# A change to a kernel

A Trainium2 kernel in Tile. Each change is traced through the code before it is run; then its result is given, and at the end why.

## The inputs

From the reference program:

~~~python
D_MODEL = 1024
BATCH = 1
SEQ = 1024
DEPTH = 1
D_MIX = 2 * D_MODEL
ATTN_WIDTH = D_MIX // 2
SB_HEAD_DIM = 64
SB_HEADS = ATTN_WIDTH // SB_HEAD_DIM
SB_BLOCK = 128
SSD_WIDTH = D_MIX - ATTN_WIDTH
SSD_HEAD_DIM = 64
SSD_HEADS = SSD_WIDTH // SSD_HEAD_DIM
SSD_GROUPS = 2
SSD_STATE = 128
SSD_CONV_K = 4
SSD_CHUNK = 128
SSD_CONV_CH = SSD_WIDTH + 2 * SSD_GROUPS * SSD_STATE
IN_SPLITS = (ATTN_WIDTH, ATTN_WIDTH, ATTN_WIDTH, SSD_WIDTH, SSD_WIDTH,
             SSD_GROUPS * SSD_STATE, SSD_GROUPS * SSD_STATE, SSD_HEADS)
D_IN = sum(IN_SPLITS)
MEM_LEN = 256
XA_HEADS = 4
XA_HEAD_DIM = D_MODEL // XA_HEADS
D_FF = 2816
EPS = 1e-6
kernel_name = "hybrid_sb_ssd_macaron_layer"
_drawn_inputs = setup_inputs
def setup_inputs(seed: int = 0) -> dict:
    key = jax.random.key(seed)
    ks = iter(jax.random.split(key, 40))
    def w(shape, fan_in):
        return jax.random.normal(next(ks), (DEPTH,) + shape, jnp.float32) * fan_in ** -0.5
    def gain(n):
        return 1.0 + 0.02 * jax.random.normal(next(ks), (DEPTH, n), jnp.float32)
    x = jax.random.normal(next(ks), (BATCH, SEQ, D_MODEL), jnp.float32)
    mem = jax.random.normal(next(ks), (BATCH, MEM_LEN, D_MODEL), jnp.float32)
    dt0 = jnp.exp(jax.random.uniform(next(ks), (DEPTH, SSD_HEADS), jnp.float32,
                                     math.log(1e-3), math.log(1e-1)))
    dt_bias = dt0 + jnp.log(-jnp.expm1(-dt0))
    a_log = jnp.log(jax.random.uniform(next(ks), (DEPTH, SSD_HEADS), jnp.float32, 1.0, 16.0))
    return {
        "x": x, "mem": mem,
        "ffn1_pre_g": gain(D_MODEL),
        "ffn1_w_gu": w((D_MODEL, 2 * D_FF), D_MODEL),
        "ffn1_w_down": w((D_FF, D_MODEL), D_FF),
        "ffn1_post_g": gain(D_MODEL),
        "mix_pre_g": gain(D_MODEL),
        "w_in": w((D_MODEL, D_IN), D_MODEL),
        "conv_w": w((SSD_CONV_K, SSD_CONV_CH), SSD_CONV_K),
        "conv_b": 0.02 * jax.random.normal(next(ks), (DEPTH, SSD_CONV_CH), jnp.float32),
        "dt_bias": dt_bias,
        "a_log": a_log,
        "d_skip": 1.0 + 0.1 * jax.random.normal(next(ks), (DEPTH, SSD_HEADS), jnp.float32),
        "ssd_norm_g": gain(SSD_WIDTH),
        "attn_norm_g": gain(ATTN_WIDTH),
        "w_out": w((D_MIX, D_MODEL), D_MIX),
        "mix_post_g": gain(D_MODEL),
        "xa_pre_g": gain(D_MODEL),
        "mem_g": gain(D_MODEL),
        "xa_wq": w((D_MODEL, D_MODEL), D_MODEL),
        "xa_wkv": w((D_MODEL, 2 * D_MODEL), D_MODEL),
        "xa_wo": w((D_MODEL, D_MODEL), D_MODEL),
        "xa_post_g": gain(D_MODEL),
        "ffn2_pre_g": gain(D_MODEL),
        "ffn2_w_gu": w((D_MODEL, 2 * D_FF), D_MODEL),
        "ffn2_w_down": w((D_FF, D_MODEL), D_FF),
        "ffn2_post_g": gain(D_MODEL),
    }
def setup_inputs(seed=0):
    import zlib
    import numpy as np
    out = dict(_drawn_inputs(seed))
    spreads = {}
    factors = {'ffn1_pre_g': 3.666,
     'ffn1_post_g': 5.249,
     'mix_pre_g': 3.197,
     'conv_b': 3.94,
     'ssd_norm_g': 5.686,
     'attn_norm_g': 5.826,
     'mix_post_g': 4.117,
     'xa_pre_g': 4.922,
     'mem_g': 3.336,
     'xa_post_g': 17.598,
     'ffn2_pre_g': 30.755,
     'ffn2_post_g': 45.034,
     'd_skip': 8.0}
    for name, (base, spread) in spreads.items():
        noise = np.random.default_rng([zlib.crc32(name.encode()), seed]).standard_normal(out[name].shape)
        drawn = base * np.exp(spread * noise) if base else spread * noise
        out[name] = __import__('jax').numpy.asarray(drawn.astype(out[name].dtype))
    for name, factor in factors.items():
        out[name] = (out[name] * factor).astype(out[name].dtype)
    return out
~~~

## The kernel

This version passes the check below. Parts that the changes do not touch are left out, as marked.

~~~python
from contextlib import ExitStack, contextmanager
import numpy as np
import concourse.bacc as bacc
import concourse.bass as bass
import concourse.tile as tile
from concourse import mybir
from concourse.bass_utils import run_bass_kernel_spmd
F32 = mybir.dt.float32
F32R = mybir.dt.float32r
BF16 = mybir.dt.bfloat16
AF = mybir.ActivationFunctionType
ALU = mybir.AluOpType
AX = mybir.AxisListType
PSUM = bass.MemoryType.PSUM
P = 128
S = 1024
H = 512
KT = 8
D_MODEL = 1024
NFF = 22
MEM = 256
EPS = 1e-6
BIG = 131072.0
PARAMS = [
# ... lines 25 to 29 left out
PCOL = {}
# ... lines 31 to 34 left out
NPAR = _c
NOSYNC = mybir.DependencyInfo(mybir.DependencyClass.NoSync, mybir.DependencyReason.DATA)
class Kern:
    def __init__(self, nc, tc, ap):
        self.nc, self.tc, self.ap = nc, tc, ap
        self.uid = 0
        self.clock = 0.0
        self.prev = None
        self.floating = None
        self.pins = []
        self.later = []
        self.inlater = False
    def nm(self, base):
        self.uid += 1
        return f"{base}_{self.uid}"
    def t(self, pool, shape, dt, tag, bufs=None):
        kw = {} if bufs is None else {"bufs": bufs}
        return pool.tile(shape, dt, tag=tag, name=self.nm(tag), **kw)
    @contextmanager
    def pools(self, tag, left, right):
        with ExitStack() as st:
            def pool(n, **kw):
                return st.enter_context(
                    self.tc.tile_pool(name=self.nm(tag + n), bufs=1, reuse_waits="tile", **kw)
                )
            yield [pool(n) for n in left] + [pool(n, side="right") for n in right] + [pool("ps", space=PSUM)]
    def par(self, name, i=0, n=1):
        c, _ = PCOL[name]
        return self.params[:, c + i : c + i + n]
    def _after(self, ins, prev):
        self.tc.add_manual_dep(ins, prev.name, NOSYNC, reason="order on TensorE")
# ... lines 66 to 81 left out
    def kp(self, inst):
        if self.inlater:
            self.tc.keep_in_program_order(inst)
    def run_later(self, upto):
        self.inlater = True
        self.later.sort(key=lambda x: x[0])
        while self.later and self.later[0][0] <= upto:
            self.later.pop(0)[1]()
        self.inlater = False
    def mm(self, out, lhsT, rhs, start, stop):
        n = 1
        for d in out.shape[1:]:
            n *= d
        dt = rhs.dtype
        cost = n * 0.422 * (4 if dt == F32 else 1)
        if dt == F32R and n < 256:
            cost = 213.0
        self._pe(self.nc.tensor.matmul(out, lhsT, rhs, start=start, stop=stop), cost)
    def tr(self, out, src, ident=None):
        self._pe(self.nc.tensor.transpose(out, src, self.ident if ident is None else ident), 109.0)
    @contextmanager
    def pinned(self, at):
        self.floating = []
        yield
        if self.floating:
            self.pins.append((at, self.floating[0]))
        self.floating = None
    @staticmethod
    def run_all(gen):
        for _ in gen:
            pass
    def merge(self, a, ta, b, tb):
        ca = cb = 0.0
        live = [True, True]
        while live[0] or live[1]:
            i = 0 if live[0] and (not live[1] or ca * tb <= cb * ta) else 1
            t0 = self.clock
            try:
                next((a, b)[i])
            except StopIteration:
                live[i] = False
            d = self.clock - t0
            if i == 0:
                ca += d
            else:
                cb += d
    def wtile(self, src, gain):
        nc = self.nc
        raw = self.t(self.wp, [P, KT, P], F32, "wraw", bufs=2)
        nc.sync.dma_start(out=raw, in_=src)
        if gain is not None:
            nc.gpsimd.tensor_tensor(
                out=raw, in0=raw, in1=gain.unsqueeze(2).to_broadcast([P, KT, P]), op=ALU.mult
            )
        hi = self.t(self.wp, [P, KT, P], F32R, "whi", bufs=3)
        lo = self.t(self.wp, [P, KT, P], F32R, "wlo", bufs=3)
        self.split(hi, lo, raw)
        return hi, lo
    def wstream(self, srcs, ahead=1):
        q = []
        srcs = list(srcs)
        while srcs or q:
            while srcs and len(q) <= ahead:
                q.append(self.wtile(*srcs.pop(0)))
            yield q.pop(0)
    def split(self, hi, lo, src, eng=None):
        self.kp(self.nc.scalar.copy(hi, src))
        self.kp(
            (eng or self.nc.vector).tensor_tensor(out=lo, in0=src, in1=hi.bitcast(F32), op=ALU.subtract)
        )
    def mm3(self, ps, pairs, first=True, last=True):
        n = len(pairs)
        for i, (wh, wl, xh, xl) in enumerate(pairs):
            self.mm(ps, wh, xh, first and i == 0, False)
            self.mm(ps, wh, xl, False, False)
            self.mm(ps, wl, xh, False, last and i == n - 1)
    def proj(self, w, hh):
        wh, wl = w
        ps = self.t(self.mmp, [P, H], F32, "mm")
        for k in range(KT):
            self.mm3(
                ps, [(wh[:, k, :], wl[:, k, :], self.XH[hh][k], self.XL[hh][k])], k == 0, k == KT - 1
            )
            yield
        return ps
    def kvproj(self, w, mh, ml):
        wh, wl = w
        ps = self.t(self.mmp, [P, H], F32, "mm")[:, 0:MEM]
        for k in range(KT):
            self.mm3(
                ps, [(wh[:, k, :], wl[:, k, :], mh[k // 4][:, k % 4, :], ml[k // 4][:, k % 4, :])],
                k == 0, k == KT - 1,
            )
            if k % 2 == 1:
                yield
        return ps
    def proj_now(self, w, hh):
        g = self.proj(w, hh)
        while True:
            try:
                next(g)
            except StopIteration as e:
                return e.value
    def rms_cols(self, groups, c, ones=None, r2=None):
        nc = self.nc
        ps = self.t(self.msp, [P, H], F32, "ms", bufs=1)
        nb = 0
        for accs in groups:
            for b in range(accs[0].shape[1] // P):
                for i, acc in enumerate(accs):
                    self.mm(
                        ps[:, nb : nb + 1], acc[:, b * P : (b + 1) * P],
                        (self.ones if ones is None else ones)[: acc.shape[0], 0:1], i == 0, i == len(accs) - 1,
                    )
                nb += 1
        if r2 is not None:
            self.kp(nc.vector.tensor_tensor(out=c, in0=ps[:, 0:nb], in1=r2, op=ALU.mult))
            self.kp(nc.vector.tensor_tensor(out=c, in0=c, in1=r2, op=ALU.mult))
            self.kp(nc.scalar.activation(c, c, AF.Sqrt, bias=self.eps))
        else:
            self.kp(nc.scalar.activation(c, ps[:, 0:nb], AF.Sqrt, bias=self.eps))
        self.kp(nc.vector.reciprocal(c, c))
        if r2 is not None:
            self.kp(nc.vector.tensor_tensor(out=c, in0=c, in1=r2, op=ALU.mult))
    def rms_rows(self, c, r):
        nc = self.nc
        pool, tag = self.msp, "ms"
        nb = c.shape[1]
        dg = self.t(self.tp, [P, 4, P], F32, "dg", bufs=1)
        self.kp(
            nc.vector.tensor_tensor(
                out=dg[:, 0:nb, :], in0=self.ident[:, :].unsqueeze(1).to_broadcast([P, nb, P]),
                in1=c.unsqueeze(2).to_broadcast([P, nb, P]), op=ALU.mult,
            )
        )
        ps = self.t(pool, [P, H], F32, tag, bufs=1)
        self.mm(ps[:, 0 : nb * P], self.one, dg[:, 0:nb, :].rearrange("p a b -> p (a b)"), True, True)
        self.kp(nc.scalar.copy(r, ps[:, 0 : nb * P]))
    def sumsq(self, accs, i, src):
        nc = self.nc
        if i < 2:
            self.kp(nc.scalar.square(accs[i], src))
        else:
            sq = self.t(self.tp, [P, H], F32, f"sq{i % 2}")[:, 0 : src.shape[-1]]
            self.kp(nc.scalar.square(sq, src))
            eng = nc.gpsimd if i % 2 else nc.vector
            self.kp(eng.tensor_tensor(out=accs[i % 2], in0=accs[i % 2], in1=sq, op=ALU.add))
    def new_accs(self, n=H):
        return [self.t(self.fp, [P, H], F32, f"acc{i}")[:, 0:n] for i in range(2)]
    def xl(self, hh, dt):
        return self.t(self.xp, [P, H], dt, f"xl{hh}", bufs=KT + 1)
    def resid(self, hh, step, start=0):
        def one(d):
            XH, XL = self.XH[hh][d].bitcast(F32), self.XL[hh][d].bitcast(F32)
            self.XL[hh][d] = self.xl(hh, F32)
            self.kp(self.nc.gpsimd.tensor_tensor(out=self.XL[hh][d], in0=XH, in1=XL, op=ALU.add))
        self.later += [(self.clock + start + step * d, lambda d=d: one(d)) for d in range(KT)]
    def post(self, hh, gname, r2, out=None, step=None, cs=slice(0, H)):
        nc = self.nc
        n = cs.stop - cs.start
        nb = n // P
        accs = self.new_accs(n)
        for d in range(KT):
            self.sumsq(accs, d, self.F[hh][d][:, cs])
        c = self.t(self.tp, [P, 4], F32, "cpost", bufs=2)[:, 0:nb]
        r = self.t(self.fp, [P, H], F32, "rpost", bufs=1)[:, 0:n]
        def cols():
            self.rms_cols([accs], c, r2=None if r2 is None else r2[:, cs.start // P : cs.stop // P])
        def rows():
            self.rms_rows(c, r)
        def apply(d):
            F = self.F[hh][d][:, cs]
# ... lines 254 to 257 left out
            )
            self.kp(nc.vector.tensor_tensor(out=F, in0=F, in1=self.XL[hh][d][:, cs], op=ALU.add))
            if out is not None:
                nc.sync.dma_start(out=out[d, :, hh * H + cs.start : hh * H + cs.stop], in_=F)
                return
            self.XL[hh][d] = self.xl(hh, F32R)
            self.split(self.XH[hh][d], self.XL[hh][d], F, nc.gpsimd if d % 2 == 0 else nc.vector)
        accs2 = []
        def presum(d):
            if d == 0:
                accs2.extend(self.new_accs())
            self.sumsq(accs2, d, self.F[hh][d])
        T0 = self.clock
        if step is None:
            with self.pinned(T0 + 2500):
                cols()
            with self.pinned(T0 + 6000):
                rows()
            for d in range(KT):
                apply(d)
            if out is None:
                for d in range(KT):
                    presum(d)
                self.pre(hh, accs2, T0 + 23000, T0 + 28000)
            return
        t1, t2, t3 = (6000, 11000, 14000) if step > 2500 else (4500, 9000, 11000)
        q = [(t1, cols), (t2, rows)]
        for d in range(KT):
            t = t3 + step * d
            q.append((t, lambda d=d: apply(d)))
            if out is None:
                q.append((t + 800, lambda d=d: presum(d)))
        if out is None:
            c2 = self.t(self.rp, [P, 4], F32, f"cpre{hh}", bufs=2)
            r2_ = self.t(self.rp, [P, H], F32, f"rpre{hh}", bufs=1)
            q.append((t + t1 + 4000, lambda: self.rms_cols([accs2], c2)))
            q.append((t + t2 + 4000, lambda: self.rms_rows(c2[:, :], r2_)))
            self.next_norm = (r2_, c2)
        self.later += [(T0 + t, f) for t, f in q]
    def flush(self, hh):
        self.run_later(float("inf"))
        self.R[hh], self.C[hh] = self.next_norm
    def pre(self, hh, accs, t1, t2):
        c = self.t(self.rp, [P, 4], F32, f"cpre{hh}", bufs=2)
        r = self.t(self.rp, [P, H], F32, f"rpre{hh}", bufs=1)
        with self.pinned(t1):
            self.rms_cols([accs], c)
        with self.pinned(t2):
            self.rms_rows(c[:, :], r)
        self.R[hh], self.C[hh] = r, c
    def rows_of(self, c, tag, pool, bufs=1):
        r = self.t(pool, [P, c.shape[1] * P], F32, tag, bufs=bufs)
        self.rms_rows(c, r)
        return r
    def dtile(self, src):
        raw = self.t(self.dp, [P, 2, 256], F32, "draw", bufs=2)
        self.nc.sync.dma_start(out=raw, in_=src)
        wh = self.t(self.dp, [P, 2, 256], F32R, "dhi", bufs=self.db)
        wl = self.t(self.dp, [P, 2, 256], F32R, "dlo", bufs=self.db)
        self.split(wh, wl, raw)
        return wh, wl
    def down(self, blocks, halves, first, cs=slice(0, H)):
        nc = self.nc
        n = cs.stop - cs.start
        for q in range(4):
            ws = [self.dtile(src[q]) for src, _ in blocks]
            out = [
                (2 * q + dd, hh, slice(dd * P, (dd + 1) * P), self.t(self.dnp, [P, H], F32, "dn", bufs=4)[:, 0:n])
                for dd in range(2) for hh in halves
            ]
            ks = [(i, k) for i in range(len(blocks)) for k in range(2)]
            for j, (i, k) in enumerate(ks):
                for d, hh, c, ps in out:
                    xh, xl = blocks[i][1][(k, hh)]
                    self.mm3(
                        ps, [(ws[i][0][:, k, c], ws[i][1][:, k, c], xh[:, cs], xl[:, cs])], j == 0, j == len(ks) - 1
                    )
                    if j < len(ks) - 1:
                        continue
                    F = self.F[hh][d][:, cs]
                    if first:
                        nc.vector.tensor_copy(F, ps)
                    else:
                        nc.vector.tensor_tensor(out=F, in0=F, in1=ps, op=ALU.add)
    def new_F(self):
        self.F = [[self.t(self.fp, [P, H], F32, f"F{hh}{d}") for d in range(KT)] for hh in range(2)]
    def ffn(self, wgu, wdn, gpre, gpost, out=None, begin=None):
        nc = self.nc
        with self.pools("ff", ["a"], ["f"]) as (sp, fp, dnp):
# ... lines 347 to 349 left out
            NB = NFF // 2
            def gate(ps, hh):
                t = self.t(sp, [P, H], F32, "ft", bufs=2)
                nc.vector.tensor_tensor(out=t, in0=ps, in1=self.R[hh], op=ALU.mult)
                nc.scalar.activation(t, t, AF.Silu)
                return t
            def up(t, ps):
                nc.vector.tensor_tensor(out=t, in0=t, in1=ps, op=ALU.mult)
                hi = self.t(sp, [P, H], F32R, "hhi", bufs=7)
                lo = self.t(sp, [P, H], F32R, "hlo", bufs=7)
                self.split(hi, lo, t, nc.gpsimd)
                return hi, lo
            def one(f, hh, act):
                t = gate(self.proj_now(next(W), hh), hh)
                act[(f, hh)] = up(t, self.proj_now(next(W), hh))
            def both(f, act):
                w = next(W)
                ts = [gate(self.proj_now(w, hh), hh) for hh in range(2)]
                w = next(W)
                for hh in range(2):
                    act[(f, hh)] = up(ts[hh], self.proj_now(w, hh))
            idx = list(range(4 * NB))
            if begin is None:
                idx = [0, 1, 2, 3, 4, 5] + [0, 1, 2, 3, 4, 5] + idx[6:]
            idx += idx[-4:]
            W = [(wgu[i], g) for i in idx]
            act = {}
            if begin is None:
                W = self.wstream(W)
# ... lines 379 to 384 left out
            else:
# ... lines 386 to 395 left out
                W = self.wstream(W[3:])
# ... lines 397 to 430 left out
    def ssd(self):
        nc, ap = self.nc, self.ap
        g = self.par("mix_pre_g", 0, 8)
        with self.pools("ss", ["a"], ["b"]) as (ep, sp, pp):
            def evac(ps, u, hh):
                nc.vector.tensor_tensor(out=u[:, hh * H : (hh + 1) * H], in0=ps, in1=self.R[hh], op=ALU.mult)
            def conv(u, ti, out):
                nc.scalar.activation(
                    out, u, AF.Identity, scale=self.par("conv_w", 4 * ti + 3), bias=self.par("conv_b", ti)
                )
                for k in range(3):
                    o = out[:, 3 - k : S]
                    nc.vector.scalar_tensor_tensor(
                        out=o, in0=u[:, 0 : S - 3 + k], scalar=self.par("conv_w", 4 * ti + k), in1=o,
                        op0=ALU.mult, op1=ALU.add,
                    )
            def silu(tiles):
                for x in tiles:
                    nc.scalar.activation(x, x, AF.Silu)
            def conv_tile(w, ti, tag, bufs):
                u = self.t(ep, [P, S], F32, "u", bufs=2)
                for hh in range(2):
                    evac((yield from self.proj(w, hh)), u, hh)
                out = self.t(sp, [P, S], F32, tag, bufs=bufs)
                conv(u, ti, out)
                return out
            def z_tile(w):
                out = self.t(ep, [P, S], F32, "zs", bufs=3)
                for hh in range(2):
                    evac((yield from self.proj(w, hh)), out, hh)
                return out
            def dt_weights():
                raw = self.t(ep, [P, KT, 16], F32, "dtraw")
                nc.sync.dma_start(out=raw, in_=ap["w_dt"])
                nc.gpsimd.tensor_tensor(
                    out=raw, in0=raw, in1=g.unsqueeze(2).to_broadcast([P, KT, 16]), op=ALU.mult
                )
                w2 = self.t(ep, [P, KT, 32], F32R, "dtw")
                self.split(w2[:, :, 0:16], w2[:, :, 16:32], raw)
                return w2
            def dt_half(w2, dtT, hh):
                ps = self.t(self.mmp, [32, H], F32, "mm")
                for k in range(KT):
                    self.mm(ps, w2[:, k, :], self.XH[hh][k], k == 0, False)
                    self.mm(ps, w2[:, k, :], self.XL[hh][k], False, k == KT - 1)
                nc.vector.tensor_tensor(
                    out=dtT[:, hh * H : (hh + 1) * H], in0=ps, in1=self.R[hh][0:32, :], op=ALU.mult
                )
# ... lines 479 to 540 left out
            def bc(Bt, Ct):
                cbm = self.t(sp, [P, 8, P], F32, "cbm")
                Bl = self.t(sp, [P, 8, P], F32, "Bl")
                for c in range(8):
                    cs = slice(c * P, (c + 1) * P)
                    ps = self.t(pp, [P, 2, P], F32, "seg", bufs=2)
                    self.mm(ps[:, 0, :], Bt[:, cs], Ct[:, cs], True, True)
                    self.tr(ps[:, 1, :], Bt[:, cs])
                    nc.vector.tensor_tensor(out=cbm[:, c, :], in0=ps[:, 0, :], in1=self.tri, op=ALU.mult)
                    nc.scalar.copy(Bl[:, c, :], ps[:, 1, :])
                    yield
                return Ct, cbm, Bl
            def early(qd, c):
# ... lines 554 to 563 left out
                L = self.t(sp, [P, 4, P], F32, "L", bufs=2)
                nc.scalar.activation(L, seg, AF.Relu, scale=-1.0)
                nc.scalar.activation(L, L, AF.Exp, scale=-1.0)
                E = ed = None
                if c > 0:
                    es = self.t(pp, [P, 4, P], F32, "seg", bufs=2)
                    self.mm(es, self.side[rs], rb[rs], True, True)
                    E = self.t(sp, [P, 4, P], F32, "E", bufs=2)
# ... lines 572 to 583 left out
                M = self.t(sp, [P, 4, P], F32, "M", bufs=2)
# ... lines 585 to 643 left out
            def gates():
                while ready and ("z", ready[0]) in env:
                    qd = ready.pop(0)
                    if qd % 2 == 0:
                        if qd == 2:
                            group_norm(0)
                        yacc[:] = [self.t(sp, [P, H], F32, f"yacc{hh}") for hh in range(2)]
                    gate(qd)
# ... lines 652 to 666 left out
            def group_norm(gr):
                c = self.norm_c[gr] = self.t(self.rp, [P, 8], F32, f"cy{gr}")
                self.rms_cols([[y] for y in yacc], c, ones=self.ones512)
# ... lines 670 to 710 left out
            W = self.wstream(
                [(ap["w_ssd"][i], g) for i in range(24)] + [(ap["w_kv"][i], gm) for i in range(8)]
            )
            def fill_some(gen, n):
                for _ in range(n):
                    next(gen)
                    yield
# ... lines 718 to 747 left out
            dt_half(dtw, dtT, 0)
            for i, ti in enumerate((8, 10, 0, 1)):
                evac(self.proj_now(next(W), 1), us[i], 1)
                if i == 0:
# ... lines 752 to 759 left out
            def first():
                env["dt"] = dt_sums(*dt_wide)
                yield
                env["g", 0] = yield from bc(*outs[0:2])
# ... lines 764 to 768 left out
            self.run_all(keys(5, 8))
            group_norm(1)
    def attention(self):
        nc, ap = self.nc, self.ap
        g = self.par("mix_pre_g", 0, 8)
        with self.pools("at", ["o", "a"], []) as (op, sp, pp):
            turn = [0]
            def tr_tile(shape):
                turn[0] = (turn[0] + 1) % 3
                if turn[0]:
                    return self.t(pp, shape, F32, "tr", bufs=2)
                return self.t(self.msp, shape, F32, "ms", bufs=1)
            oacc = self.t(op, [64, S], F32, "oacc")
            gm = self.par("mem_g", 0, 8)
            W = self.wstream(
                [(ap["w_qkv"][i], g) for i in range(24)] + [(ap["w_kv"][8 + i], gm) for i in range(8)]
            )
            heads = {}
            def inproj(p):
                Q = [self.t(sp, [P, S], F32R, "q", bufs=3) for _ in range(2)]
                K = [self.t(sp, [P, S], F32R, "k", bufs=3) for _ in range(2)]
                V = [self.t(sp, [P, 8, P], F32R, "v", bufs=3) for _ in range(2)]
                QL = self.t(sp, [P, S], F32R, "ql", bufs=2)
                heads[p] = (Q, K, V, QL)
                def evac(ps, hh):
                    t = self.t(sp, [P, H], F32, "ev", bufs=2)
                    nc.vector.tensor_tensor(out=t, in0=ps, in1=self.R[hh], op=ALU.mult)
                    return t
                def vtr(hh, t):
                    ps = tr_tile([P, 4, P])
                    for j in range(4):
                        self.tr(ps[:, j, :], t[:, j * P : (j + 1) * P])
                    src = ps[:, :, :].rearrange("p j (a d) -> p a j d", a=2)
                    for a in range(2):
                        self.split(
                            V[a][:, 4 * hh : 4 * hh + 4, 0:64], V[a][:, 4 * hh : 4 * hh + 4, 64:128], src[:, a]
                        )
                def qevac(t, sl):
                    for a in range(2):
                        own = slice(a * 64, a * 64 + 64)
                        for d in range(2):
                            nc.scalar.copy(Q[a][d * 64 : d * 64 + 64, sl], t[own, :])
                        nc.vector.tensor_tensor(
                            out=QL[own, sl], in0=t[own, :], in1=Q[a][own, sl].bitcast(F32), op=ALU.subtract
                        )
                def kevac(t, sl):
                    for a in range(2):
                        own, other = slice(a * 64, a * 64 + 64), slice(64 - a * 64, 128 - a * 64)
                        nc.scalar.copy(K[a][own, sl], t[own, :])
                        nc.vector.tensor_tensor(
                            out=K[a][other, sl], in0=t[own, :], in1=K[a][own, sl].bitcast(F32), op=ALU.subtract
                        )
                h0, h1 = slice(0, H), slice(H, S)
                wq = next(W)
                qevac(evac((yield from self.proj(wq, 0)), 0), h0)
# ... lines 824 to 838 left out
            def scores(p, a, c):
                Q, K = (x[a] for x in heads[p][:2])
                QL = heads[p][3]
                own = slice(a * 64, a * 64 + 64)
                A = []
                for i in (2 * c, 2 * c + 1):
                    Wd = (i + 1) * P
                    w0 = Wd if Wd <= 512 else P * ((i + 2) // 2)
                    nb = self.t(sp, [P, S + 1], F32, "nb", bufs=2)
                    be = self.t(sp, [P, S], F32, "be", bufs=4)
                    tsl = slice(i * P, (i + 1) * P)
                    for s0, s1 in ((0, w0), (w0, Wd)):
                        n = s1 - s0
# ... lines 852 to 857 left out
                        if last:
                            self.mm(z[:, n - P : n], self.identb, self.maskb, False, True)
                        nc.scalar.activation(nb[:, s0:s1], z[:, 0:n], AF.Sigmoid, scale=-0.125)
                        nc.scalar.activation(be[:, s0:s1], z[:, 0:n], AF.Sigmoid, scale=0.125)
                    nc.gpsimd.memset(nb[:, Wd : Wd + 1], 1.0)
                    nc.vector.tensor_tensor_scan(
                        out=nb[:, 0:Wd][:, ::-1], data0=nb[:, 0:Wd][:, ::-1], data1=nb[:, 0:Wd][:, ::-1],
                        initial=1.0, op0=ALU.mult, op1=ALU.bypass,
                    )
                    (nc.gpsimd if i % 2 == 0 else nc.vector).tensor_tensor(
                        out=be[:, 0:Wd], in0=be[:, 0:Wd], in1=nb[:, 1 : Wd + 1], op=ALU.mult
                    )
                    A.append(be)
                    yield
                return A
            def finish(p, a, c, av):
                both = self.t(self.tp, [P, H], F32, "sq0")[0:64, :]
                tl, o = both[:, 0:256], both[:, 256:512]
                nc.scalar.copy(tl, av[64:128, :])
                nc.vector.tensor_tensor(out=o, in0=av[0:64, :], in1=tl, op=ALU.add)
                csl = slice(c * 256, (c + 1) * 256)
                nc.sync.dma_start(out=self.mix_d[p][a * 64 : a * 64 + 64, csl], in_=o)
                if p == 0 and a == 0:
                    nc.scalar.square(oacc[:, csl], o)
                else:
                    nc.scalar.square(tl, o)
                    nc.gpsimd.tensor_tensor(out=oacc[:, csl], in0=oacc[:, csl], in1=tl, op=ALU.add)
            box = {}
            def transpose(p, a, c, A, jj):
                edge = jj == c
                tr = tr_tile([P, 4, P])
                ath = self.t(sp, [P, 4, P], F32R, "ath", bufs=4)
                atl = self.t(sp, [P, 4, P], F32R, "atl", bufs=4)
                first = 1 if edge else 0
                if edge:
                    for x in (ath, atl):
                        nc.gpsimd.memset(x[:, 0, :].bitcast(F32), 0.0)
                for n in range(first, 4):
                    b = 2 * jj + 1 - n // 2
                    self.tr(tr[:, n, :], A[n % 2][:, b * P : (b + 1) * P])
                self.split(ath[:, first:4, :], atl[:, first:4, :], tr[:, first:4, :])
                def prod():
                    V = heads[p][2][a]
                    if jj == 0:
                        box["av"] = self.t(self.mmp, [P, H], F32, "mm")[:, 0:256]
                    av = box["av"]
                    for j in range(2):
                        x = slice(2 - 2 * j, 4 - 2 * j)
                        for src in (ath, atl):
                            self.mm(
                                av, V[:, 2 * jj + j, :], src[:, x, :].rearrange("p a b -> p (a b)"),
                                jj == 0 and j == 0 and src is ath, edge and j == 1 and src is atl,
                            )
                    if edge:
                        finish(p, a, c, av)
                return prod
            prods = []
            pend = []
            def drain(n):
                while len(prods) > n:
                    prods.pop(0)[1]()
                    yield
            def values(p, a, c, A):
                for jj in range(c + 1):
                    prods.append((p, transpose(p, a, c, A, jj)))
                    yield
                    yield from drain(3)
            def units(p):
                for a in range(2):
                    for c in range(4):
                        A = yield from scores(p, a, c)
                        if pend:
                            yield from values(*pend.pop())
                        pend.append((p, a, c, A))
            def mem_prep():
                m = [self.t(sp, [P, 4, MEM], F32R, t, bufs=n) for t, n in (("q", 3), ("k", 3), ("v", 3), ("ql", 2))]
                for q in range(2):
                    for i in range(2):
                        raw = self.t(sp, [P, 2, MEM], F32, "ev", bufs=2)
                        nc.sync.dma_start(out=raw, in_=ap["memT"][:, 4 * q + 2 * i : 4 * q + 2 * i + 2, :])
                        self.split(m[q][:, 2 * i : 2 * i + 2, :], m[2 + q][:, 2 * i : 2 * i + 2, :], raw)
                return m[0:2], m[2:4]
            def memory_values(mh, ml):
                rm = self.t(self.tp, [P, H], F32, "sq1")[:, 0:MEM]
                self.rms_rows(self.mem_c[:, :], rm)
                yield
                for n in range(8):
                    ps = yield from self.kvproj(next(W), mh, ml)
                    t = self.t(sp, [P, H], F32, "ev", bufs=2)[:, 0:MEM]
                    nc.vector.tensor_tensor(out=t, in0=ps, in1=rm, op=ALU.mult)
                    pend_v.append((n, t))
                    if n > 0:
                        vout(*pend_v.pop(0))
                        yield
                vout(*pend_v.pop(0))
            pend_v = []
            def vout(n, t):
                pt = tr_tile([P, 2, P])
                for m in range(2):
                    self.tr(pt[:, m, :], t[:, m * P : (m + 1) * P])
                o = self.t(op, [P, 4, P], F32R, "vo")
                self.split(o[:, 0:2, :], o[:, 2:4, :], pt)
                cc = slice((n % 2) * P, (n % 2) * P + P)
                for j in range(2):
                    nc.sync.dma_start(
                        out=self.kv_d[n // 2][2 + j].bitcast(F32)[:, :, cc], in_=o[:, 2 * j : 2 * j + 2, :].bitcast(F32)
                    )
            def tail():
                yield from units(7)
                yield from values(*pend.pop())
                yield from drain(0)
            self.run_all(inproj(0))
            for p in range(7):
                self.merge(units(p), 24000, inproj(p + 1), 32500)
            mem, last = mem_prep(), tail()
            while not pend or pend[0][0] < 7 or any(p < 7 for p, _ in prods):
                next(last)
            self.merge(last, 22000, memory_values(*mem), 18000)
            c = self.norm_c[2] = self.t(self.rp, [P, 8], F32, "ca")
            with self.pinned(self.clock + 5000):
                self.rms_cols([[oacc]], c)
    def mix_out(self):
        nc, ap = self.nc, self.ap
        with self.pools("mo", ["r", "a"], ["f"]) as (rp, sp, fp0, dnp):
            self.F = [
                [self.t(fp, [P, H], F32, f"F{hh}{d}") for d in range(KT)] for hh, fp in enumerate((fp0, self.fp))
            ]
            ga, gs = self.par("attn_norm_g", 0, 8), self.par("ssd_norm_g", 0, 8)
            W = self.wstream(
                [(ap["w_out"][8 * part + d], gs if part else ga) for _ in range(2) for part in (1, 0) for d in range(8)],
                ahead=1,
            )
            def load(kt, hh):
                raw = self.t(sp, [P, H], F32, "oraw", bufs=4)
                nc.sync.dma_start(out=raw, in_=self.mix_d[kt][:, hh * H : (hh + 1) * H])
                hi = self.t(sp, [P, H], F32R, "ohi", bufs=10)
                lo = self.t(sp, [P, H], F32R, "olo", bufs=10)
                self.split(hi, lo, raw)
                return hi, lo
            passes = [(hh, part) for hh in range(2) for part in (1, 0)]
            acts = {}
            def prefetch(n, k):
                if n < 4:
                    hh, part = passes[n]
                    acts.setdefault(n, []).append(load(8 * part + k, hh))
            def norm_row(i, hh, at):
                r = self.t(rp, [P, H], F32, f"rn{i}")
                with self.pinned(self.clock + at):
                    self.rms_rows(self.norm_c[i][:, 4 * hh : 4 * hh + 4], r)
                return r
            for k in range(8):
                prefetch(0, k)
            R = {0: norm_row(0, 0, 6500), 1: norm_row(1, 0, 8000)}
            self.resid(0, 8000)
            for n, (hh, part) in enumerate(passes):
                X = acts.pop(n)
                if not part:
                    R[2] = norm_row(2, hh, 1000)
                for d0 in range(0, 8, 2):
                    ws = [next(W), next(W)]
                    ps = {}
                    for kk in range(2):
                        for j in range(2):
# ... lines 1021 to 1030 left out
                            F = self.F[hh][d0 + j]
                            if part and kk == 0:
                                nc.vector.tensor_tensor(out=F, in0=ps[j], in1=R[0], op=ALU.mult)
                            else:
                                t = self.t(self.tp, [P, H], F32, "sq0")
                                nc.vector.tensor_tensor(out=t, in0=ps[j], in1=R[1 if part else 2], op=ALU.mult)
                                nc.gpsimd.tensor_tensor(out=F, in0=F, in1=t, op=ALU.add)
                    prefetch(n + 1, d0)
                    prefetch(n + 1, d0 + 1)
                if n == 1:
                    R = {0: norm_row(0, 1, 500), 1: norm_row(1, 1, 1500)}
# ... lines 1042 to 1048 left out
    def xattn(self):
        nc, ap = self.nc, self.ap
        g = self.par("xa_pre_g", 0, 8)
        with self.pools("xf", ["a", "b"], []) as (sp, sp2, pp):
            wq = [(ap["w_q"][i], g) for i in range(8)]
            wo = [(ap["w_o"][i], None) for i in range(8)]
            W = self.wstream(wq + wq[0:4] + wo + wq[4:8] + wo)
            K, V, q, p, o = {}, {}, {}, {}, {0: [], 1: []}
            def load(d, s, tag, bufs, n0):
                d[s] = [self.t(sp, [P, 2, MEM], F32R, f"{tag}{n}", bufs=bufs) for n in range(2)]
                for n in range(2):
                    nc.gpsimd.dma_start(out=d[s][n], in_=self.kv_d[s % 4][n0 + n])
            scale = []
            def qproj(s):
                hh = s // 4
                q[s] = []
                for i in range(2):
                    ps = yield from self.proj(next(W), hh)
                    hi = self.t(sp, [P, H], F32R, "qh", bufs=4)
                    lo = self.t(sp, [P, H], F32R, "ql", bufs=4)
                    self.split(hi, lo, ps)
                    q[s].append((hi, lo))
            def scores(s):
                KH, KL = K[s]
# ... lines 1073 to 1092 left out
            def values(s):
                VH, VL = V[s]
# ... lines 1095 to 1113 left out
            def zip_(*gens):
                gens = list(gens)
                while gens:
                    for x in list(gens):
                        try:
                            next(x)
                            yield
                        except StopIteration:
                            gens.remove(x)
            def out_part(ps, w, hh, k0, k1):
                for k in range(k0, k1):
                    self.mm3(ps, [(w[0][:, k, :], w[1][:, k, :], *o[hh][k])], k == 0, k == 7)
                    yield
            def out_parts(k0, k1, n=2):
                for i in range(n):
                    yield from out_part(ps[i], ws[i], 1, k0, k1)
            def out_copy(ps, hh):
                F = self.t(self.fp, [P, H], F32, f"F1{len(self.F[hh])}")
                nc.scalar.copy(F, ps)
                self.F[hh].append(F)
# ... lines 1134 to 1185 left out
    def run(self):
        nc, tc, ap = self.nc, self.tc, self.ap
        with tc.tile_pool(name="const", bufs=1) as cp, tc.tile_pool(name="state", bufs=1, reuse_waits="tile") as xp, \
                tc.tile_pool(name="rp", bufs=1) as rp, tc.tile_pool(name="tp", bufs=1) as tp, \
                tc.tile_pool(name="wp", bufs=1, reuse_waits="tile") as wp, \
                tc.tile_pool(name="mmp", bufs=3, space=PSUM) as mmp, \
                tc.tile_pool(name="msp", bufs=1, space=PSUM) as msp:
            self.rp, self.tp, self.mmp, self.msp = rp, tp, mmp, msp
            self.params = self.t(cp, [P, NPAR], F32, "params")
            nc.sync.dma_start(out=self.params, in_=ap["params"])
            self.XH = [[self.t(xp, [P, H], F32R, f"xh{hh}{d}") for d in range(KT)] for hh in range(2)]
            self.xp, self.wp = xp, wp
            self.XL = [[self.xl(hh, F32R) for d in range(KT)] for hh in range(2)]
            self.R, self.C = [None, None], [None, None]
            self.ident = self.t(cp, [P, P], F32, "ident")
            self.tri = self.t(cp, [P, P], F32, "tri")
            self.ones = self.t(cp, [P, 1], F32, "ones")
            self.ones512 = self.t(cp, [P, 1], F32, "ones512")
            self.onesr = self.t(cp, [P, P], F32R, "onesr")
            self.side = self.t(cp, [P, P], F32R, "side")
            self.identb = self.t(cp, [P, P], BF16, "identb")
            self.maskb = self.t(cp, [P, P], BF16, "maskb")
            self.eps = self.t(cp, [P, 1], F32, "eps")
            nc.gpsimd.memset(self.eps, EPS)
            nc.gpsimd.memset(self.ones, 1.0 / D_MODEL)
            nc.gpsimd.memset(self.ones512, 1.0 / 512.0)
            self.one = self.onesr.bitcast(F32)
            nc.gpsimd.memset(self.one, 1.0)
            def consts():
                cst = self.t(self.fp, [P, 3, P], F32, "rpost")
                nc.sync.dma_start(out=cst, in_=ap["consts"])
                nc.scalar.copy(self.ident, cst[:, 0, :])
                nc.scalar.copy(self.tri, cst[:, 1, :])
                nc.vector.tensor_copy(self.side, self.par("sel", 5).to_broadcast([P, P]))
                nc.scalar.copy(self.identb, cst[:, 0, :])
                nc.scalar.copy(self.maskb, cst[:, 2, :])
                for n in ("ffn1_post_g", "ffn2_post_g"):
                    g = self.par(n, 0, 8)
                    nc.vector.tensor_scalar(out=g, in0=g, scalar1=0.5, scalar2=None, op0=ALU.mult)
            def load_x(hh):
                accs = self.new_accs()
                for d in range(KT):
                    x = self.F[hh][d]
                    nc.sync.dma_start(out=x, in_=ap["xT"][d, :, hh * H : (hh + 1) * H])
                    self.split(self.XH[hh][d], self.XL[hh][d], x)
                    self.sumsq(accs, d, x)
                return accs
            def begin(step):
                if step == 0:
                    self.acc0 = load_x(0)
                else:
                    consts()
                    self.pre(0, self.acc0, 4000, 8000)
                    self.pre(1, load_x(1), 24000, 28000)
# ... lines 1240 to 1247 left out
            with tc.tile_pool(name="f", bufs=1, reuse_waits="tile", side="right") as self.fp:
# ... lines 1249 to 1251 left out
def _consts():
    i = np.arange(P)
    ident = (i[:, None] == i[None, :]).astype(np.float32)
    tri = (i[:, None] <= i[None, :]).astype(np.float32)
    mask = np.where(i[None, :] >= i[:, None], np.float32(-BIG), np.float32(0.0)).astype(np.float32)
    return np.ascontiguousarray(np.stack([ident, tri, mask], axis=1))
def _select():
    i = np.arange(P) % 32
    n = i // 4
    one, hi = n % 2 == 0, n // 2 % 2 == 0
    cols = [one & hi, one & ~hi, ~one, ~one & hi, ~one & ~hi, one]
    cols = [c.astype(np.float32) for c in cols]
    cols[3], cols[4] = -cols[3], -cols[4]
    return np.stack(cols + [(i % 4 == h).astype(np.float32) for h in range(4)], axis=1)
def _tiles(w, cols):
    k = w.shape[0]
    r = w.reshape(k // P, P, w.shape[1])
    return np.ascontiguousarray(np.stack([r[:, :, c : c + P].transpose(1, 0, 2) for c in cols]))
def _dtiles(w):
    k = w.shape[0]
    return np.ascontiguousarray(w.reshape(k // 256, 2, P, 4, 256).transpose(0, 3, 2, 1, 4))
def _cols(v):
    return v.reshape(-1, P).T
def _layout(inp):
# ... lines 1276 to 1279 left out
    for n, w in PARAMS:
# ... lines 1281 to 1287 left out
        elif n in ("dt_bias", "a_log"):
            par.append(np.tile(v[None, :], (P, 1)))
# ... lines 1290 to 1315 left out
def build(arrays):
    nc = bacc.Bacc("TRN2", target_bir_lowering=False, num_devices=1)
    ap = {
        n: nc.dram_tensor(f"in_{n}", v.shape, mybir.dt.from_np(v.dtype), kind="ExternalInput").ap()
        for n, v in arrays.items()
    }
    ap["out"] = nc.dram_tensor("out_h", (KT, P, S), F32, kind="ExternalOutput").ap()
    with tile.TileContext(nc) as tc:
        Kern(nc, tc, ap).run()
    return nc
def kernel(**inputs):
    arrays = _layout(inputs)
    nc = build(arrays)
    r = run_bass_kernel_spmd(nc, [{f"in_{n}": v for n, v in arrays.items()}], core_ids=[0])
    out = np.asarray(r.results[0]["out_h"]).reshape(D_MODEL, S)
    return np.ascontiguousarray(out.T).reshape(1, S, D_MODEL)
~~~

## The check

Each version is built for the chip and then run in the instruction-level simulator with its race detector on. The run must end, and the outputs must be finite and agree with the reference within bounds. A version can fail by a data race, a semaphore race, a deadlock, NaN or inf, wrong values, a read of memory that it has not written, or a refusal by the build. The simulator fills memory that was never written with NaN and refuses most reads of bytes that still belong to an earlier tile. Tile gives a tile its slot at its first write; tiles of one tag take their slots in the order in which the code first writes them, while other ready work may be reordered; a deadlock over slots is found when the kernel is built.

## Change 1, to the kernel above

~~~diff
--- before.py
+++ after.py
@@ -182,16 +182,17 @@
                 next(g)
             except StopIteration as e:
                 return e.value
-    def rms_cols(self, groups, c, ones=None, r2=None):
+    def rms_cols(self, groups, c, ones=None, r2=None, rows_of=None):
         nc = self.nc
         ps = self.t(self.msp, [P, H], F32, "ms", bufs=1)
         nb = 0
-        for accs in groups:
+        for g, accs in enumerate(groups):
+            rows = slice(0, P) if rows_of is None else rows_of[g]
             for b in range(accs[0].shape[1] // P):
                 for i, acc in enumerate(accs):
                     self.mm(
                         ps[:, nb : nb + 1], acc[:, b * P : (b + 1) * P],
-                        (self.ones if ones is None else ones)[: acc.shape[0], 0:1], i == 0, i == len(accs) - 1,
+                        (self.ones if ones is None else ones)[rows, 0:1], i == 0, i == len(accs) - 1,
                     )
                 nb += 1
         if r2 is not None:
@@ -778,7 +779,7 @@
                 if turn[0]:
                     return self.t(pp, shape, F32, "tr", bufs=2)
                 return self.t(self.msp, shape, F32, "ms", bufs=1)
-            oacc = self.t(op, [64, S], F32, "oacc")
+            oacc = self.t(op, [P, H], F32, "oacc")
             gm = self.par("mem_g", 0, 8)
             W = self.wstream(
                 [(ap["w_qkv"][i], g) for i in range(24)] + [(ap["w_kv"][8 + i], gm) for i in range(8)]
@@ -871,17 +872,19 @@
                     yield
                 return A
             def finish(p, a, c, av):
-                both = self.t(self.tp, [P, H], F32, "sq0")[0:64, :]
-                tl, o = both[:, 0:256], both[:, 256:512]
+                both = self.t(self.tp, [P, H], F32, "sq0")
+                tl, o = both[0:64, 0:256], both[0:64, 256:512]
+                rows, cols = slice(c // 2 * 64, c // 2 * 64 + 64), slice(c % 2 * 256, c % 2 * 256 + 256)
+                acc, sq = oacc[rows, cols], both[rows, 0:256]
                 nc.scalar.copy(tl, av[64:128, :])
                 nc.vector.tensor_tensor(out=o, in0=av[0:64, :], in1=tl, op=ALU.add)
                 csl = slice(c * 256, (c + 1) * 256)
                 nc.sync.dma_start(out=self.mix_d[p][a * 64 : a * 64 + 64, csl], in_=o)
                 if p == 0 and a == 0:
-                    nc.scalar.square(oacc[:, csl], o)
+                    nc.scalar.square(acc, o)
                 else:
-                    nc.scalar.square(tl, o)
-                    nc.gpsimd.tensor_tensor(out=oacc[:, csl], in0=oacc[:, csl], in1=tl, op=ALU.add)
+                    nc.scalar.square(sq, o)
+                    nc.gpsimd.tensor_tensor(out=acc, in0=acc, in1=sq, op=ALU.add)
             box = {}
             def transpose(p, a, c, A, jj):
                 edge = jj == c
@@ -955,7 +958,7 @@
                 pt = tr_tile([P, 2, P])
                 for m in range(2):
                     self.tr(pt[:, m, :], t[:, m * P : (m + 1) * P])
-                o = self.t(op, [P, 4, P], F32R, "vo")
+                o = self.t(op, [P, 4, P], F32R, "vo", bufs=2)
                 self.split(o[:, 0:2, :], o[:, 2:4, :], pt)
                 cc = slice((n % 2) * P, (n % 2) * P + P)
                 for j in range(2):
@@ -973,9 +976,10 @@
             while not pend or pend[0][0] < 7 or any(p < 7 for p, _ in prods):
                 next(last)
             self.merge(last, 22000, memory_values(*mem), 18000)
+            halves = [slice(0, 64), slice(64, 128)]
             c = self.norm_c[2] = self.t(self.rp, [P, 8], F32, "ca")
             with self.pinned(self.clock + 5000):
-                self.rms_cols([[oacc]], c)
+                self.rms_cols([[oacc[h]] for h in halves], c, rows_of=halves)
     def mix_out(self):
         nc, ap = self.nc, self.ap
         with self.pools("mo", ["r", "a"], ["f"]) as (rp, sp, fp0, dnp):
~~~

### Trace

1. The diff, hunk by hunk.
 - `rms_cols` gains `rows_of`. The loop becomes `for g, accs in enumerate(groups)`, and the ones operand is cut by `rows` instead of `: acc.shape[0]`. It touches the one-bank PSUM tile `ps` (tag "ms", bufs=1).
 - `oacc` goes from `[64, S]` to `[P, H]` in pool `op`.
 - `finish` keeps all of `both` (tag "sq0"). It picks `rows, cols` from `c`, names `acc` and `sq`, and squares and adds through these.
 - `vo` goes from the pool's one buffer to `bufs=2`.
 - The tail of `attention` passes two groups, `oacc[0:64]` and `oacc[64:128]`, with `rows_of=halves`.

2. Packing of `oacc`. The values of `rows, cols` are: c=0 gives 0:64, 0:256; c=1 gives 0:64, 256:512; c=2 gives 64:128, 0:256; c=3 gives 64:128, 256:512. These four rectangles cover [128, 512] once each. Are all four written before they are added to? For p=0, a=0, `units` runs c=0..3. Each product list ends at the `edge` product, which calls `finish` with `nc.scalar.square(acc, o)`. `prods` is popped from the front, so those four calls precede a=1. The first writes precede the accumulating reads, and this question closes.

3. `finish` at c=1 (p=1). `tl` is `both[0:64, 0:256]`, and `sq` is the same rectangle. `copy(tl, av[64:128])`, the add into `o` and `square(sq, o)` have the same hazards as before. At c=3, `sq` is `both[64:128, 0:256]`, which does not overlap `tl`. It is written by `nc.scalar.square(sq, o)` before GpSimd reads it. Rows 64:128 of `both` are otherwise unwritten in this tile; is anything there read at c<2? `sq` stays on rows 0:64 then, so no.

4. Legality of the shifted operands. The ScalarE square reads partitions 0:64 and writes 64:128 at c>=2. The retained `nc.scalar.copy(tl, av[64:128, :])` moves 64 lanes the other way, from start 64 to start 0. The GpSimd add has `acc`, `acc` and `sq`, all starting at the same partition (0 or 64) and all in SBUF. The VectorE add has `av[0:64]` in PSUM and `tl` at SBUF partition 0, giving one PSUM input. All are legal.

 Tile orders the ScalarE write before the GpSimd read, since both go through the tracked tile. The next "sq0" user reuses the slot only after the release, which depends on all accessors, the DMA of `o` included.

5. Space. `oacc` was 1024*4 = 4096 bytes per partition and is now 512*4 = 2048. One `vo` is 4*128*4 = 2048 bytes, and two are 4096. Before: 4096+2048 = 6144. After: 2048+4096 = 6144. Pool `op` does not grow.

6. `vo` with two slots. `vout(n)` writes `o` by `split`, then two DMAs read it. vout(2) reuses the slot of vout(0) after those DMAs. Tags are first written in code order, and no holder of one slot waits on a later `vo`. No cycle appears.

7. Other callers of `rms_cols`. With `rows_of` None, `rows` is 0:128. The printed accumulators are `new_accs` ([P, ...]) and `yacc` ([P, H]), so the slice is what `: acc.shape[0]` gave. The name `g` is local and shadows nothing used there.

8. The new call in numbers. `oacc[h]` has shape [64, 512], so each group has 4 blocks:
 - g=0: `self.mm(ps[:, 0:1] .. ps[:, 3:4], oacc[0:64, b*128:(b+1)*128], ones512[0:64, 0:1], True, True)`
 - g=1: `ps[:, 4:5] .. ps[:, 7:8]`, with lhsT on partitions 64:128 and ones on 64:128.

 Columns 0..3 are tokens 0..511 and columns 4..7 are tokens 512..1023, which matches `norm_c[i][:, 4 * hh : 4 * hh + 4]`. `ones512` is [P, 1], set on all 128 rows by the memset. Contraction rows agree between the two operands. Each sum takes one matmul with start True, so a later start that clears has_written bits in the bank spoils no open sum. The arithmetic is right.

9. The same eight matmuls as writes to PSUM. Group 0 contracts 64 rows from partition 0, which is row tile 0. Group 1 contracts 64 rows from partition 64, which is row tile 64. Both use one tiling mode: 64 rows, 128 columns. All outputs are `ps[:, nb : nb + 1]`, on all four quadrants of the single "ms" bank. Can nb=3 and nb=4 be in the array at once?

 The Trainium skill's page "TensorE: Matmul & The Clock Gate" states that matmuls of distinct row groups run concurrently, with starts about 4 ns apart. Its page "PSUM — Partial Sum Buffer" states that two TensorE writes from different row tiles of one tiling mode into one bank × quadrant raise the collision, with silently wrong sums at 1 to 2 columns. Outputs here are one column wide.

10. Does anything put a wait between nb=3 and nb=4? Both instructions are on TensorE and write disjoint columns of one tile. Tile gives two TensorE instructions queue order only, and that does not cover different row tiles; each row tile would need its own PSUM tile. The printed `_after` adds `NOSYNC`, "order on TensorE", which is an order without a semaphore. `_pe` is left out, and the printed class of its edge carries no wait. No reader comes between them: the Sqrt activation on `ps[:, 0:nb]` comes after all eight.

 Could a full-array matmul fall between the groups? `pinned` floats the chain beside other work, and nothing printed forces a matmul between nb=3 and nb=4. Such an accident would not be a wait either.

11. Was this already so before? The old call was `[[oacc]]` with 64 rows from partition 0 for all eight columns: one row tile, writes kept in order in the array. The other printed `rms_cols` and `rms_rows` calls contract 128 rows. `early` uses `self.side[rs], rb[rs]`, but its `rs` lines are left out. The one printed product of that kind fills its own "seg" tile. `scores` leaves out its products too, so nothing can be concluded from it. The change of row tile inside one bank is new in this call.

12. Weighing. Values, first writes, slots, space and engine operands all close. What remains is the boundary between groups 0 and 1: rows 0:64 then rows 64:128, same bank and quadrants, no wait. It recurs on any schedule that keeps the eight in order. The forecast is a PSUM bank conflict between two TensorE writes, reported as a race. The doubt is whether the detector models row tiles for such small fp32 products. If it does not, the numbers come out right and the version passes.

Verdict before the run: it fails with a data race (chance of passing: 24 in 100).

### Result

The version failed with a data race.

~~~text
PsumBankConflict: PSUM bank conflict (core 0): PE WRITE(ms_2881_14819) and the earlier PE WRITE(ms_2881_14819) both use PSUM bank 3, partitions 0-31, and nothing orders them: the earlier instruction is PE instruction #8174 and engine PE is only synchronized with PE instructions through #8146. PSUM collision: two Tensor Engine matmuls from different row tiles (stationary operands at SBUF partitions 0 and 64, tiling mode 64x128) write the same PSUM bank quadrant (partitions 0-127 and 0-127) without ordering. The PE array runs different row tiles of one tiling mode concurrently; on trn2 this is NRT error 1004 (PSUM_COLLISION) at 4 or more fp32 columns per matmul and silently wrong sums at 1-2 columns.
Prior Instruction I-14823 :  PE Matmult out=[dt.float32@ms_2881_14819_set+3:[[512, 128], [1, 1]]] in=[dt.float32@ones_36_112_set:[[1, 64], [1, 1]], dt.float32@oacc_1516_8315_set+384:[[512, 64], [1, 128]]] start_tensor_calc=True stop_tensor_calc=True tile_size=(64, 128) tile_position=(0, 0) 
Current Instruction I-14824 :  PE Matmult out=[dt.float32@ms_2881_14819_set+4:[[512, 128], [1, 1]]] in=[dt.float32@ones_36_112_set+64:[[1, 64], [1, 1]], dt.float32@oacc_1516_8315_set+32768:[[512, 64], [1, 128]]] start_tensor_calc=True stop_tensor_calc=True tile_size=(64, 128) tile_position=(64, 0) 
~~~

## Trying a fix

Steps 9 and 10 found it: I-14823 (column 3, position (0, 0)) and I-14824 (column 4, position (64, 0)) share PSUM bank 3 in `ms_2881_14819` without a wait. Each half needs its own "ms" tile; reusing the one slot supplies that wait without another bank.

~~~diff
--- before.py
+++ after.py
@@ -979,6 +979,7 @@
             halves = [slice(0, 64), slice(64, 128)]
             c = self.norm_c[2] = self.t(self.rp, [P, 8], F32, "ca")
-            with self.pinned(self.clock + 5000):
-                self.rms_cols([[oacc[h]] for h in halves], c, rows_of=halves)
+            for i, h in enumerate(halves):
+                with self.pinned(self.clock + 5000 + 750 * i):
+                    self.rms_cols([[oacc[h]]], c[:, 4 * i : 4 * i + 4], rows_of=[h])
     def mix_out(self):
         nc, ap = self.nc, self.ap
~~~

The second "ms" tile can be written only after the Sqrt activation has read the first, and that activation waits for the first four matmuls. Each tile then sees one row tile. The PSUM bank count stays, and `c` gets columns 0:4 and 4:8. The new risk is one more floating chain on the single "ms" slot; its pin precedes the 6500 of `norm_row`, in code order. The left-out pin handling leaves a small doubt, so a pass is likely. Chance of passing: 88 in 100.

The patched version passed the check.

The pass confirms that taking the single "ms" slot twice orders the two halves; the patched version was not run on a chip. It cures the fault and keeps the packed `oacc` and two `vo` slots. It gives up any overlap of the halves' matmuls and adds a second Sqrt and reciprocal. "needs its own" is too strong: a wait between the halves in one tile would do. The 750 offset was not tested alone.

## Why change 1 failed

The deciding rule stands in the Trainium skill's page on PSUM: TensorE writes from different row tiles of one tiling mode need ordering when they share a bank and quadrant, and queue order does not give it. Before the change, `[[oacc]]` had 64 rows from partition 0 for all eight columns, so one row tile. On a chip the sums could come out wrong: the page reports silently wrong sums at 1 to 2 columns.

The trace in hindsight. The forecast was right, by the right cause; steps 9 and 10 decided it. Step 8 is false in one operand: "`ones512[0:64, 0:1]`". The call passes no `ones`, so the operand is `self.ones`, memset to 1.0 / D_MODEL = 1/1024, and the message shows `ones_36`. With 1/512 the mean square would double, so the step's "The arithmetic is right" holds for `self.ones` and not for the operand it wrote. The failing run settles the doubt of step 12: the detector does model row tiles for one-column fp32 matmuls. It also settles step 10's doubt about the left-out `_pe`: it gave this pair no ordering that counts. Step 10's "each row tile would need its own PSUM tile" is too strong: a wait between the row tiles in one tile would do as well.

To carry over. When a change packs data onto more partitions and contracts each partition range by its own matmul, compare the start partitions of the matmuls that write one PSUM bank and quadrant; different row tiles of one tiling mode there need a wait or an explicit drain between them, even on disjoint columns.
